# A change to a kernel

A Trainium2 kernel in raw Bass. Each change is traced through the code before it is run; then its result is given, and at the end why.

## The inputs

From the reference program:

~~~python
D_MODEL = 1024
BATCH = 1
SEQ = 256
DEPTH = 1
HEAD_DIM = 64
Q_BLOCK = 128
N_BRANCH = 4
BRANCH_WIDTH = 256
MOBA_HEADS = 4
MOBA_BLOCK = 256
MOBA_TOPK = 3
DIFF_HEADS = 4
DIFF_QK_DIM = 32
DIFF_V_DIM = 2 * DIFF_QK_DIM
SB_HEADS = 4
SWA_Q_HEADS = 4
SWA_KV_HEADS = 2
SWA_WINDOW = 128
REL_BUCKETS = 32
REL_MAX_DIST = 128
N_BIAS_HEADS = MOBA_HEADS + DIFF_HEADS + SWA_Q_HEADS
N_GROUPS = 4
EXPERTS_PER_GROUP = 8
N_EXPERTS = N_GROUPS * EXPERTS_PER_GROUP
EXPERT_TOPK = 2
D_EXPERT = 512
MOE_BLOCK = 128
NORM_EPS = 1e-6
MOBA_COLS = 3 * MOBA_HEADS * HEAD_DIM
DIFF_COLS = DIFF_HEADS * (4 * DIFF_QK_DIM + DIFF_V_DIM)
SB_COLS = 3 * SB_HEADS * HEAD_DIM
SWA_COLS = (SWA_Q_HEADS + 2 * SWA_KV_HEADS) * HEAD_DIM
IN_COLS = MOBA_COLS + DIFF_COLS + SB_COLS + SWA_COLS
kernel_name = "hybrid_gated_moba_diff_stickbreak_swa_hmoe"
_drawn_inputs = setup_inputs
def setup_inputs(seed: int = 0) -> dict:
    key = jax.random.key(seed)
    ks = jax.random.split(key, 24)
    def nrm(k, shape, scale):
        return jax.random.normal(k, shape, jnp.float32) * scale
    return {
        "x": nrm(ks[0], (BATCH, SEQ, D_MODEL), 1.0),
        "rel_bias": nrm(ks[1], (REL_BUCKETS, N_BIAS_HEADS), 0.5),
        "g_mix": 1.0 + nrm(ks[2], (DEPTH, D_MODEL), 0.02),
        "w_in": nrm(ks[3], (DEPTH, D_MODEL, IN_COLS), D_MODEL ** -0.5),
        "diff_lq1": nrm(ks[4], (DEPTH, DIFF_QK_DIM), 0.1),
        "diff_lk1": nrm(ks[5], (DEPTH, DIFF_QK_DIM), 0.1),
        "diff_lq2": nrm(ks[6], (DEPTH, DIFF_QK_DIM), 0.1),
        "diff_lk2": nrm(ks[7], (DEPTH, DIFF_QK_DIM), 0.1),
        "diff_subln": 1.0 + nrm(ks[8], (DEPTH, DIFF_V_DIM), 0.02),
        "swa_sinks": nrm(ks[9], (DEPTH, SWA_Q_HEADS), 1.0),
        "w_gate": nrm(ks[10], (DEPTH, N_BRANCH, D_MODEL, D_MODEL), D_MODEL ** -0.5),
        "w_br": nrm(ks[11], (DEPTH, N_BRANCH, BRANCH_WIDTH, D_MODEL), BRANCH_WIDTH ** -0.5),
        "w_o": nrm(ks[12], (DEPTH, D_MODEL, D_MODEL), D_MODEL ** -0.5),
        "g_ffn": 1.0 + nrm(ks[13], (DEPTH, D_MODEL), 0.02),
        "w_route_group": nrm(ks[14], (DEPTH, D_MODEL, N_GROUPS), D_MODEL ** -0.5),
        "b_route_group": nrm(ks[15], (DEPTH, N_GROUPS), 0.01),
        "w_route_expert": nrm(ks[16], (DEPTH, D_MODEL, N_EXPERTS), D_MODEL ** -0.5),
        "b_route_expert": nrm(ks[17], (DEPTH, N_EXPERTS), 0.01),
        "w1": nrm(ks[18], (DEPTH, N_EXPERTS, D_MODEL, D_EXPERT), D_MODEL ** -0.5),
        "w3": nrm(ks[19], (DEPTH, N_EXPERTS, D_MODEL, D_EXPERT), D_MODEL ** -0.5),
        "w2": nrm(ks[20], (DEPTH, N_EXPERTS, D_EXPERT, D_MODEL), D_EXPERT ** -0.5),
        "g_final": 1.0 + nrm(ks[21], (D_MODEL,), 0.02),
    }
def setup_inputs(seed=0):
    import zlib
    import numpy as np
    out = dict(_drawn_inputs(seed))
    spreads = {}
    factors = {'diff_subln': 9.782,
     'swa_sinks': 45.652,
     'b_route_group': 64.0,
     'b_route_expert': 4.767,
     'g_final': 7.523,
     'g_ffn': 3.242}
    for name, (base, spread) in spreads.items():
        noise = np.random.default_rng([zlib.crc32(name.encode()), seed]).standard_normal(out[name].shape)
        drawn = base * np.exp(spread * noise) if base else spread * noise
        out[name] = jnp.asarray(drawn.astype(out[name].dtype))
    for name, factor in factors.items():
        out[name] = (out[name] * factor).astype(out[name].dtype)
    return out
~~~

## The kernel

This version passes the check below. Parts that the changes do not touch are left out, as marked.

~~~python
from contextlib import ExitStack
# ... lines 2 to 7 stand in the diff
AX = mybir.AxisListType.X
P = 128
TOK = 256
NT = TOK // P
D = 1024
KD = D // P
HD = 64
EPS = 1e-6
BANK = 512
NEG = 1.0e30
C_ID, C_GE, C_LT, C_ONE, C_SLOT, C_IOTA, C_DIAG = 0, 128, 256, 384, 512, 576, 608
C_EPS, C_UNIT, C_W = 992, 993, 994
CAP = 64
NG, EPG = 4, 8
NE = NG * EPG
DE = 512
CE = DE // P
# ... lines 25 to 31 stand in the diff
LOOPS = 4
MAP = 3 * P
TILE_COLS = [(0, P), (P, MAP)]
A_, B_, C_BR, D_ = range(4)
QK = dict(Aq=0, Ak=2, Bq1=4, Bq2=5, Bk1=6, Bk2=7, Cq=8, Ck=10, Dq=12, Dk=14)
V_AT = [0, 256, 512, 768]
LAM_INIT = 0.2
def projection_blocks():
    s64, s32 = HD ** -0.5, 32 ** -0.5
    out = []
    out += [(0, 128 * i, "T", i, (-s64 if i < 2 else 1.0)) for i in range(4)]
    out += [(1, 0, "V", (A_, t), 1.0) for t in range(NT)]
    out += [(1, 256, "T", 4, -s32), (1, 384, "T", 5, -s32)]
    out += [(2, 0, "T", 6, 1.0), (2, 128, "T", 7, 1.0)]
    out += [(2, 256, "V", (B_, t), 1.0) for t in range(NT)]
# ... lines 47 to 53 stand in the diff
    ends = [max(i for i, b in enumerate(blocks) if b[0] == u) + 1 for u in range(6)]
    stream = [("in", u, 0) for u in range(6)] + [("gate", 0, 0), ("gate", 0, 1)]
    for b in range(1, 4):
# ... lines 57 to 65 stand in the diff
            size = 4
            for n in shape[1:]:
                size *= n
            if offset is None:
                offset = at[0]
                at[0] += (size + 31) // 32 * 32
            return nc.alloc_sbuf_tensor_at(name, list(shape), dt, offset=offset)
        sem = lambda name: ctx.enter_context(nc.semaphore(name))
        bank = [ctx.enter_context(nc.psum_tensor(f"bank{i}", [P, BANK], F32)) for i in range(8)]
# ... lines 75 to 81 stand in the diff
        gmix = place("gmix", [P, KD])
        gffn = place("gffn", [P, KD])
        sub = place("sub", [P, HD])
        sinks = place("sinks", [P, 4])
        nsink = place("nsink", [P, 4])
        lqk = place("lqk", [P, 2, 2, 32])
        lam = place("lam", [P, 8])
        ss = place("ss", [P, 2])
        rs = place("rs", [P, 2])
        nm = place("nm", [P, 2, 2, 2])
        lsum = place("lsum", [P, 2, 2, 2])
        esink = place("esink", [P, 2, 2])
# ... lines 94 to 105 stand in the diff
        bmask = place("bmask", [12, MAP], offset=shared + 7168 + 64 + 1536)
        dvec = place("dvec", [12, MAP], offset=shared + 7168 + 64 + 3072)
        at[0] = ring_at
        qk = place("qk", [P, 16, TOK])
        bias = place("bias", [P, 12, TOK])
        prob0 = place("prob0", [P, 2, MAP])
        prob = (prob0, prob1)
        assert at[0] <= ring_at + 8 * UNIT
        at[0] = shared
        xT = place("xT", [P, KD, P])
# ... lines 116 to 124 left out
        eg = place("eg", [P, NT, NG])
# ... lines 126 to 131 left out
        asg = place("asg", [P, NT, NE])
        gate = place("gate", [P, NT, NE])
# ... lines 134 to 138 left out
        assert at[0] <= ring_at
        dram_vec = nc.dram_tensor("dram_vec", (12, MAP), F32, kind="Internal").ap()
        ident = cst[:, C_ID:C_ID + P]
        at_or_after = cst[:, C_GE:C_GE + P]
        before = cst[:, C_LT:C_LT + P]
        ones = cst[:, C_ONE:C_ONE + P]
        slot_no = cst[:, C_SLOT:C_SLOT + CAP]
# ... lines 146 to 156 stand in the diff
        main, over = moe_sems("moe"), moe_sems("over")
        s_over_unit = [sem(f"s_over_unit{i}") for i in range(PAIR_UNITS)]
        s_over_slot = sem("s_over_slot")
        def arrived(eng, unit):
            eng.wait_ge(s_unit[unit % RING1], 16 * (unit // RING1 + 1))
        def slot_of(n):
            return (n + FIRST) % RING
        def unit_value(n, i=0):
            k = slot_of(n)
            first = (k - FIRST) % RING
            return i * (16 * PAIR_UNITS * STEP // RING) + 16 * (slot_uses[k] + (n - first) // RING + 1)
# ... lines 168 to 171 left out
        def expert_source(r, expert):
            w = (a["w1"], a["w3"], a["w2"])[r // 2]
            e = expert + r % 2
            rows = CE if r >= 4 else KD
# ... lines 176 to 180 left out
        def _(sp):
            for t in range(NT):
                sp.dma_start(x[:, t, :], a["x"][0, t * P:(t + 1) * P, :]).then_inc(s_x[t], 16)
            sp.dma_start(cst[:], a["constants"]).then_inc(s["cst"], 16)
            sp.dma_start(gmix[:], a["g_mix"][0].rearrange("(p k) -> p k", k=KD)).then_inc(s["small"], 16)
            sp.dma_start(relb[:], a["rel_bias"]).then_inc(s["small"], 16)
            sp.dma_start(onehot[:], a["bucket_onehot"]).then_inc(s["small"], 16)
            sp.dma_start(bmask[:], a["bias_mask"]).then_inc(s["small"], 16)
            for i, n in enumerate(("diff_lq1", "diff_lk1", "diff_lq2", "diff_lk2")):
                sp.dma_start(lqk[:, i // 2, i % 2, :], a[n][0].partition_broadcast(P)).then_inc(s["small"], 16)
            sp.dma_start(sub[:], a["diff_subln"][0].partition_broadcast(P)).then_inc(s["small"], 16)
            sp.dma_start(sinks[:], a["swa_sinks"][0].partition_broadcast(P)).then_inc(s["small"], 16)
            def released(u):
                kind, i, n = stream[u]
                if kind == "in":
                    sp.wait_ge(s["proj"], ends[i])
                elif kind == "gate":
                    sp.wait_ge(s["gate"], 4 * i + 2 * n + 2)
# ... lines 199 to 205 stand in the diff
                if u >= RING1:
                    released(u - RING1)
                dst = units[u % RING1]
# ... lines 209 to 215 stand in the diff
                elif kind == "br":
                    src = a["w_br"][0, i].rearrange("(c p) n -> p c n", p=P)
                    dst = dst[:, 0:2 * D].rearrange("p (c n) -> p c n", c=2)
                else:
                    src = w_o[:, :, BANK * i:BANK * (i + 1)]
                    dst = dst[:].rearrange("p (k n) -> p k n", k=KD)
                sp.dma_start(dst, src).then_inc(s_unit[u % RING1], 16)
            def load_expert_unit(n, i=0, loop=False):
                if n < RING and not loop:
# ... lines 225 to 230 stand in the diff
                    sp.wait_ge(*free_of(n - RING, i))
                p, r = divmod(n, PAIR_UNITS)
                sp.dma_start(unit_view(slot_of(n), r), expert_source(r, (i * STEP + p) * 2)).then_inc(s_unit[slot_of(n)], 16)
            head = 2 * PAIR_UNITS
            for n in range(head):
                load_expert_unit(n)
            span = STEP * PAIR_UNITS
            with sp.Fori(0, LOOPS) as i:
# ... lines 239 to 242 left out
            sp.wait_ge(s["flag"], 1)
            crowded = sp.value_load(flag[0:1, 0:1])
            with sp.If(crowded > CAP):
                sp.wait_ge(main["Y"], 2 * PAIRS)
                with sp.Fori(0, BLOCKS - 1) as b:
                    with sp.Fori(0, PAIRS) as p:
                        sp.wait_ge(over["comb"], b * PAIRS + p + 1)
                        for r in range(PAIR_UNITS):
                            sp.dma_start(unit_view(r, r), expert_source(r, p * 2)).then_inc(s_over_unit[r], 16)
                sp.wait_ge(over["comb"], (BLOCKS - 1) * PAIRS + 1)
            sp.wait_ge(main["comb"], PAIRS)
            for t in range(NT):
                sp.wait_ge(s["fx"], t + 1)
                sp.dma_start(out[0, t * P:(t + 1) * P, :], x[:, t, :]).then_inc(s["stored"], 16)
            sp.wait_ge(s["stored"], 16 * NT)
        @block.gpsimd
        def _(pool):
            pool.wait_ge(s["dvec"], 1)
# ... lines 261 to 266 stand in the diff
        def _(act):
            chain = [0]
            def link(ins):
                chain[0] += 1
                ins.then_inc(s["chain_a"], 1)
                act.wait_ge(s["chain_a"], chain[0])
            act.dma_start(gffn[:], a["g_ffn"][0].rearrange("(p k) -> p k", k=KD)).then_inc(s["wr"], 16)
            act.dma_start(wr[:, :, 0:NG], a["w_route_group"][0].rearrange("(p k) n -> p k n", k=KD)).then_inc(s["wr"], 16)
            act.dma_start(wr[:, :, NG:], a["w_route_expert"][0].rearrange("(p k) n -> p k n", k=KD)).then_inc(s["wr"], 16)
            act.dma_start(rbias[:, 0:NG], a["b_route_group"][0].partition_broadcast(P)).then_inc(s["wr"], 16)
            act.dma_start(rbias[:, NG:], a["b_route_expert"][0].partition_broadcast(P)).then_inc(s["wr"], 16)
            def root(n, src, scale, dst, done):
                act.wait_ge(s["sums"], n)
                nc.scalar.activation(dst, src, ACT.Sqrt, bias=eps, scale=scale).then_inc(done, 1)
            act.wait_ge(s["cst"], 16)
            for t in range(NT):
                root(t + 1, ss[:, t:t + 1], 1.0 / D, rs[:, t:t + 1], s["rms"])
            act.wait_ge(s["lamx"], 1)
            nc.scalar.activation(lam[:, 2:4], lam[:, 0:2], ACT.Exp).then_inc(s["lame"], 1)
            def block_out(i):
                unit, col, kind, to, scale = blocks[i]
                src = bank[i % 8][:, 0:TOK]
                if kind in "TK":
                    return qk[:, to, :], src, scale
# ... lines 291 to 300 stand in the diff
                pr = prob[par]
                if b == D_:
                    act.wait_ge(s["norm"], h + 1)
                    for t in range(NT):
                        nc.scalar.activation(esink[:, par, t:t + 1], sinks[:, h:h + 1], ACT.Exp,
# ... lines 306 to 308 left out
                if b == C_BR:
                    link(nc.scalar.activation(pr[:, 1, :], pr[:, 0, :], ACT.Abs))
                    link(nc.scalar.activation(pr[:, 1, :], pr[:, 1, :], ACT.Exp, scale=-1.0))
                    return
                for mp in range(2 if b == B_ else 1):
                    for t, (c0, c1) in enumerate(TILE_COLS):
                        last = nc.scalar.activation(pr[:, mp, c0:c1], pr[:, mp, c0:c1], ACT.Exp, scale=-1.0,
                                                    bias=nm[:, par, mp, t:t + 1], accum_out=lsum[:, par, mp, t:t + 1])
                last.then_inc(s["maps"] if b == B_ else s["probs"], 1)
            def keys_on_rows(st):
                if st >= 1:
                    act.wait_ge(s["pv"], st)
                if st // 4 == C_BR:
                    act.wait_ge(s["dd"], st % 4 + 1)
                    nc.scalar.activation(pT[:], prob[st % 2][:, 0, :], ACT.Exp).then_inc(s["pt"], 1)
                else:
                    act.wait_ge(s["ptps"], st + 1)
                    nc.scalar.activation(pT[:], bank[2][:, 0:MAP], ACT.Copy).then_inc(s["pt"], 1)
            exponentials(0)
            for st in range(16):
# ... lines 329 to 331 left out
                    keys_on_rows(st)
                if ahead:
                    exponentials(ahead)
                if b == C_BR:
                    keys_on_rows(st)
# ... lines 337 to 342 stand in the diff
                    act.wait_ge(s["mrg"], 4 * (b - 1) + h + 1)
                nc.scalar.activation(sig[:, t, n * BANK:(n + 1) * BANK], bank[4 + st % 2][:], ACT.Tanh,
                                     scale=0.5).then_inc(s["tanh"], 1)
                if st == 7:
# ... lines 347 to 356 stand in the diff
            nc.scalar.activation(eg[:], ge[:], ACT.Exp).then_inc(s["e2"], 1)
            act.wait_ge(s["eg"], 2)
            nc.scalar.activation(m[:, 6, :], m[:, 5, :], ACT.Exp).then_inc(s["e2"], 1)
            def experts(z, p, first=False):
# ... lines 361 to 367 left out
                nc.scalar.activation(hidT[:].rearrange("p c q -> p (c q)"), bank[4][:], ACT.Copy).then_inc(z["hT"], 1)
# ... lines 369 to 371 left out
                nc.scalar.activation(y[:, 0:BANK], bank[6][:], ACT.Copy).then_inc(z["y0"], 1)
# ... lines 373 to 391 left out
        def _(dve):
# ... lines 393 to 397 left out
            def squares(t, junk):
                nc.vector.tensor_tensor_reduce(out=junk, in0=x[:, t, :], in1=x[:, t, :], scale=1.0, scalar=0.0,
                                               op0=ALU.mult, op1=ALU.add, accum_out=ss[:, t:t + 1]).then_inc(s["sums"], 1)
            def normalise(t, n, done):
                dve.wait_ge(s["rms"], n)
                link(nc.vector.reciprocal(rs[:, t:t + 1], rs[:, t:t + 1]))
                nc.vector.tensor_scalar(hk[:, t, :, :], x[:, t, :].rearrange("p (q k) -> p k q", k=KD),
                                        rs[:, t:t + 1], None, ALU.mult).then_inc(done, 1)
            def scaled(dst, src, g, done):
                nc.vector.tensor_tensor(dst, src, g.unsqueeze(2).broadcast_to([P, 2, TOK]), ALU.mult).then_inc(done, 1)
            for t in range(NT):
                dve.wait_ge(s_x[t], 16)
                squares(t, hk[:, t].rearrange("p k q -> p (k q)"))
            for t in range(NT):
                normalise(t, t + 1, s["hk"])
            dve.wait_ge(s["small"], 16 * 10)
# ... lines 414 to 422 stand in the diff
            link(nc.vector.tensor_scalar(nsink[:], sinks[:], -1.0, None, ALU.mult))
            dve.wait_ge(s["lame"], 1)
            link(nc.vector.tensor_tensor(lam[:, 4:5], lam[:, 3:4], lam[:, 2:3], ALU.subtract))
            link(nc.vector.tensor_scalar(lam[:, 5:6], lam[:, 4:5], -LAM_INIT, None, ALU.add))
            neg_lam = lam[:, 5:6]
            def block_out(i):
                unit, col, kind, to, scale = blocks[i]
                src = bank[i % 8][:, 0:TOK]
                if kind in "TK":
                    return qk[:, to, :], src, scale
# ... lines 433 to 442 stand in the diff
                    keys = bias[:, table, 127::-1] if t == 0 else bias[:, table, 255::-1]
                    last = nc.vector.tensor_tensor_reduce(out=prob[par][:, mp, c0:c1], in0=src[:, c0:c1], in1=keys,
                                                          scale=1.0, scalar=4.0 * NEG, op0=ALU.add, op1=ALU.min,
                                                          accum_out=nm[:, par, mp, t:t + 1])
                return last
            def front(st):
# ... lines 449 to 451 left out
                if st >= 2:
                    dve.wait_ge(s["pt"], st - 1)
# ... lines 454 to 456 left out
                elif b == C_BR:
# ... lines 458 to 484 left out
            def log_weights(st):
                pr = prob[st % 2]
                dve.wait_ge(s["ptps"], st + 1)
                nc.vector.tensor_tensor(pr[:, 0, :], pr[:, 0, :], bank[2][:, 0:MAP], ALU.subtract).then_inc(s["dd"], 1)
            def head_output(st):
                b, h = divmod(st, 4)
                par = st % 2
                if b in (A_, D_):
# ... lines 493 to 496 left out
                    dve.wait_ge(s["pv"], st + 1)
# ... lines 498 to 500 left out
                else:
                    dve.wait_ge(s["pv"], st + 1)
                    last = nc.vector.tensor_copy(o[:, :, h * HD:(h + 1) * HD],
                                                 bank[3][:, 0:P].rearrange("p (t d) -> p t d", t=NT))
                last.then_inc(s["oev"], 1)
            def head_norms():
                heads = o[:].rearrange("p t (h d) -> p (t h) d", d=HD)
                dve.wait_ge(s["oev"], 8)
# ... lines 509 to 511 left out
                nc.vector.tensor_reduce(rms, sq, AX, ALU.add).then_inc(s["bsq"], 1)
                dve.wait_ge(s["brms"], 1)
                link(nc.vector.reciprocal(rms, rms))
                link(nc.vector.tensor_tensor(heads, heads, rms.unsqueeze(2).broadcast_to([P, 8, HD]), ALU.mult))
                nc.vector.tensor_tensor(heads, heads, sub[:].unsqueeze(1).broadcast_to([P, 8, HD]),
                                        ALU.mult).then_inc(s["ob"], 1)
            def turned(b):
                dve.wait_ge(s["oTps"], b + 1)
                if b >= 1:
                    dve.wait_ge(s["br"], 4 * b)
                nc.vector.tensor_copy(oT[:].rearrange("p c t -> p (c t)"), bank[7][:]).then_inc(s["oTs"], 1)
            def merge(b, j):
# ... lines 524 to 526 left out
                dve.wait_ge(s["br"], 4 * b + j + 1)
                dve.wait_ge(s["tanh"], 4 * b + j + 1)
                to = merged[:, t, cols] if b == 0 else chunk
                gated = nc.vector.scalar_tensor_tensor(out=to, in0=chunk, scalar=1.0, in1=bank[6 + j % 2][:],
                                                       op0=ALU.add, op1=ALU.mult)
                if b == 0:
                    gated.then_inc(s["mrg"], 1)
                else:
                    link(gated)
                    nc.vector.tensor_tensor(merged[:, t, cols], merged[:, t, cols], chunk, ALU.add).then_inc(s["mrg"], 1)
            front(0)
            for st in range(16):
# ... lines 539 to 549 left out
                    softplus(ahead)
                head_output(st)
                if b >= 1:
                    merge(b - 1, h)
                if ahead and ahead // 4 == C_BR and ahead != 8:
# ... lines 555 to 570 stand in the diff
            for t in range(NT):
                normalise(t, NT + t + 1, s["hk2"])
# ... lines 573 to 579 stand in the diff
            t32 = lambda ap: ap.unsqueeze(2).broadcast_to([P, NT, NE])
            iota = lambda n: cst[:, C_IOTA:C_IOTA + n].unsqueeze(1).broadcast_to([P, NT, n])
            dve.wait_ge(s["lg_ps"], 1)
            link(V.tensor_tensor(lg[:], bank[4][:, 0:NT * (NG + NE)].rearrange("p (t n) -> p t n", t=NT),
                                 rbias[:].unsqueeze(1).broadcast_to([P, NT, NG + NE]), ALU.add))
            link(V.tensor_reduce(m[:, 0, :], lg[:, :, 0:NG], AX, ALU.max))
            V.tensor_tensor(ge[:], lg[:, :, 0:NG], t4(m[:, 0, :]), ALU.subtract).then_inc(s["eg"], 1)
            dve.wait_ge(s["eg"], 1)
            link(V.tensor_scalar(cg[:], ge[:], 0.0, -float(NE), ALU.is_equal, ALU.mult))
# ... lines 589 to 591 left out
            dve.wait_ge(s["e2"], 1)
            link(V.tensor_reduce(m[:, 2, :], eg[:], AX, ALU.add))
            link(V.reciprocal(m[:, 2, :], m[:, 2, :]))
            link(V.tensor_scalar(ohg[:], ohg[:], -1.0, NEG, ALU.add, ALU.mult))
# ... lines 596 to 609 left out
            V.tensor_tensor(asg[:], oh1[:], oh2[:], ALU.add).then_inc(s["asg"], 1)
            V.tensor_tensor(m[:, 5, :], m[:, 4, :], m[:, 3, :], ALU.subtract).then_inc(s["eg"], 1)
            dve.wait_ge(s["e2"], 2)
# ... lines 613 to 633 left out
            def weighted(z, p, pair, first=False):
# ... lines 635 to 637 left out
                V.tensor_tensor(pickw[:].rearrange("p t (g s) -> p t g s", g=2),
                                pick[:].rearrange("p t (g s) -> p t g s", g=2),
                                gate[:, :, bass.ds(2 * pair, 2)].unsqueeze(3).broadcast_to([P, NT, 2, CAP]),
                                ALU.mult).then_inc(z["Pw"], 1)
            def gathered(z, p, first=False):
                for half in range(2):
                    dve.wait_ge(z["gat"], 2 * p + half + 1)
                    if not first:
                        dve.wait_ge(z["B"], p)
                    V.tensor_tensor(xT[:, 4 * half:4 * half + 4, :],
                                    bank[6 + half][:].rearrange("p (k q) -> p k q", k=4),
                                    gffn[:, 4 * half:4 * half + 4].unsqueeze(2).broadcast_to([P, 4, P]),
                                    ALU.mult).then_inc(z["xT"], 1)
            def hidden(z, p, first=False):
# ... lines 652 to 655 left out
                V.tensor_tensor(hid[:], sg[:].rearrange("p (q c) -> p c q", c=CE),
                                bank[5][:].rearrange("p (q c) -> p c q", c=CE), ALU.mult).then_inc(z["hid"], 1)
            def outputs(z, p, first=False):
# ... lines 659 to 661 left out
                V.tensor_copy(pickT[:].rearrange("p t q -> p (t q)"), bank[5][:, 0:TOK]).then_inc(z["ST"], 1)
                dve.wait_ge(z["Y"], 2 * p + 2)
                V.tensor_copy(y[:, BANK:], bank[7][:]).then_inc(z["y1"], 1)
# ... lines 665 to 704 left out
            for t in range(NT):
                dve.wait_ge(s["rms"], 2 * NT + t + 1)
                link(V.reciprocal(rs[:, t:t + 1], rs[:, t:t + 1]))
                V.scalar_tensor_tensor(out=x[:, t, :], in0=x[:, t, :], scalar=rs[:, t:t + 1], in1=gfin[:],
                                       op0=ALU.mult, op1=ALU.mult).then_inc(s["fx"], 1)
        @block.tensor
        def _(pe):
            mm = nc.tensor.matmul
            def transpose_rows(src, done):
                for j in range(4):
                    for kk in range(2):
                        for t in range(NT):
                            c = kk * TOK + t * P
                            last = nc.tensor.transpose(bank[j][:, c:c + P], src(t, 2 * j + kk), ident)
                    last.then_inc(done, 1)
            pe.wait_ge(s["small"], 16 * 10)
            mm(bank[7][0:12, 0:MAP], relb[:], onehot[:], start=True, stop=True).then_inc(s["tr1"], 1)
# ... lines 722 to 750 stand in the diff
            pe.wait_ge(s["projD"], nb // 2)
            def qk_rows(b, h):
                half = slice((h % 2) * HD, (h % 2) * HD + HD)
                if b == A_:
                    return [(QK["Aq"] + h // 2, QK["Ak"] + h // 2, half)]
                if b == B_:
                    rows = slice(32 * h, 32 * h + 32)
                    return [(QK["Bq1"], QK["Bk1"], rows), (QK["Bq2"], QK["Bk2"], rows)]
                if b == C_BR:
                    return [(QK["Cq"] + h // 2, QK["Ck"] + h // 2, half)]
                return [(QK["Dq"] + h // 2, QK["Dk"] + h // 2, half)]
            def scores(st):
# ... lines 763 to 766 left out
                for i, (qb, kb, r) in enumerate(maps):
                    dst = bank[i if b == B_ else st % 2]
                    if b == C_BR:
                        mm(dst[:, 0:TOK], qk[r, kb, 0:P], qk[r, qb, :], start=True, stop=True)
                        last = mm(dst[:, TOK:MAP], qk[r, kb, P:TOK], qk[r, qb, P:TOK], start=True, stop=True)
                    else:
                        mm(dst[:, 0:P], qk[r, qb, 0:P], qk[r, kb, 0:P], start=True, stop=True)
                        last = mm(dst[:, P:MAP], qk[r, qb, P:TOK], qk[r, kb, :], start=True, stop=True)
                last.then_inc(s["scores"], 1)
# ... lines 776 to 790 stand in the diff
                pe.wait_ge(s["probs"], st + 1)
                if st >= 1:
                    pe.wait_ge(s["pt"], st)
                if st // 4 == C_BR:
                    mm(bank[2][:, 0:MAP], at_or_after, prob[st % 2][:, 1, :], start=True, stop=False, skip_group_check=True)
                    last = mm(bank[2][:, P:TOK], ones, prob[st % 2][:, 1, TOK:MAP], start=False, stop=True,
# ... lines 797 to 801 left out
                last.then_inc(s["ptps"], 1)
            def values(st):
                b, h = divmod(st, 4)
                pe.wait_ge(s["pt"], st + 1)
                if st >= 1:
                    pe.wait_ge(s["oev"], st)
# ... lines 808 to 810 left out
                mm(bank[3][:, HD:2 * HD], pT[:, TOK:MAP], vv[:, 1, c:c + HD], start=False, stop=True).then_inc(s["pv"], 1)
            def turn(b):
                if b == B_:
                    pe.wait_ge(s["ob"], 1)
                pe.wait_ge(s["oev"], 4 * b + 4)
                if b >= 1:
                    pe.wait_ge(s["mrg"], 4 * b)
# ... lines 818 to 821 left out
                last.then_inc(s["oTps"], 1)
            def branch(b, j):
                n, t = divmod(j, 2)
                unit = where[("br", b, 0)]
                w = units[unit % RING1][:, 0:2 * D].rearrange("p (c n) -> p c n", c=2)
                arrived(pe, unit)
                pe.wait_ge(s["oTs"], b + 1)
                if 4 * b + j >= 2:
                    pe.wait_ge(s["mrg"], 4 * b + j - 1)
# ... lines 831 to 833 left out
                last.then_inc(s["br"], 1)
# ... lines 835 to 844 left out
                values(st)
                if b >= 1:
                    branch(b - 1, h)
            turn(3)
            for j in range(4):
# ... lines 850 to 866 stand in the diff
            pe.wait_ge(s["h2T"], 4)
            pe.wait_ge(s["wr"], 16 * 5)
# ... lines 869 to 875 stand in the diff
            mm(bank[5][:, 0:NE], before, asg[:, 0, :], start=True, stop=True)
            mm(bank[5][:, NE:2 * NE], ones, asg[:, 0, :], start=True, stop=False)
            mm(bank[5][:, NE:2 * NE], before, asg[:, 1, :], start=False, stop=True)
            mm(bank[5][:, 2 * NE:3 * NE], ones, asg[:, 0, :], start=True, stop=False)
            mm(bank[5][:, 2 * NE:3 * NE], ones, asg[:, 1, :], start=False, stop=True).then_inc(s["pos"], 1)
            pe.wait_ge(s["flag"], 1)
            def gather(z, p, first=False):
# ... lines 883 to 886 left out
                for half in range(2):
                    for k in range(4 * half, 4 * half + 4):
                        c = (k % 4) * P
                        for t in range(NT):
                            last = mm(bank[6 + half][:, c:c + P], hk[:, t, k, :], pick[:, t, :],
                                      start=(t == 0), stop=(t == NT - 1))
                    last.then_inc(z["gat"], 1)
            def up(z, p, slots, here, first=False):
                pe.wait_ge(z["xT"], 2 * p + 2)
                for w in range(2):
                    if not first:
                        pe.wait_ge((z["hT"], z["ST"])[w], p)
# ... lines 899 to 915 left out
            def down(z, p, slots, here):
                pe.wait_ge(z["hT"], p + 1)
# ... lines 918 to 1014 left out
~~~

## The check

Each version is built for the chip and then run in the instruction-level simulator with its race detector on. The run must end, and the outputs must be finite and agree with the reference within bounds. A version can fail by a data race, a semaphore race, a deadlock, NaN or inf, wrong values, a read of memory that it has not written, or a refusal by the build. The simulator fills memory that was never written with NaN and refuses most reads of bytes that still belong to an earlier tile.

## Change 1, to the kernel above

~~~diff
--- before.py
+++ after.py
@@ -2,6 +2,7 @@
 import concourse.bass as bass
 from concourse import mybir
 F32 = mybir.dt.float32
+F32R = mybir.dt.float32r
 I32 = mybir.dt.int32
 ALU = mybir.AluOpType
 ACT = mybir.ActivationFunctionType
@@ -25,7 +26,8 @@
 PAIRS = NE // 2
 BLOCKS = TOK // CAP
 UNIT = 4096
-RING, RING1 = 9, 7
+RING, RING1 = 9, 5
+FIRST = 7
 PAIR_UNITS = 6
 PEEL = 2
 STEP = 3
@@ -47,7 +49,7 @@
     out += [(3, 128 * i, "T", 8 + i, (s64 if i < 2 else 1.0)) for i in range(4)]
     out += [(4, 0, "V", (C_BR, t), 1.0) for t in range(NT)]
     out += [(4, 256, "T", 12, -s64), (4, 384, "T", 13, -s64)]
-    out += [(5, 0, "K", 14, 1.0), (5, 64, "K", 15, 1.0), (5, 128, "W", None, 1.0)]
+    out += [(5, 0, "T", 14, 1.0), (5, 128, "T", 15, 1.0), (5, 384, "W", None, 1.0)]
     return out
 def hybrid_decoder_layer(nc, a, out):
     blocks = projection_blocks()
@@ -57,9 +59,9 @@
         stream += [("gate", b, 0), ("br", b - 1, 0), ("gate", b, 1)]
     stream += [("br", 3, 0), ("wo", 0, 0), ("wo", 1, 0)]
     slot_uses = [sum(u % RING1 == s for u in range(len(stream))) for s in range(RING)]
-    slot_uses[7] = slot_uses[8] = 0
+    slot_uses = [n if k < RING1 else 0 for k, n in enumerate(slot_uses)]
     where = {x: u for u, x in enumerate(stream)}
-    FIRST = len(stream) % RING1
+    split = [x for x in stream if x[0] != "br"]
     with ExitStack() as ctx:
         at = [16512]
         def place(name, shape, dt=F32, offset=None):
@@ -75,7 +77,9 @@
         cst = place("cst", [P, C_W])
         x = place("x", [P, NT, D])
         hk = place("hk", [P, NT, KD, P])
-        hT = place("hT", [P, KD, TOK])
+        hT_at = at[0]
+        hT_hi = place("hT_hi", [P, KD, TOK], F32R)
+        h2T = place("h2T", [P, KD, TOK], offset=hT_at)
         merged = hk[:].rearrange("p t k q -> p t (k q)")
         wr = place("wr", [P, KD, NG + NE])
         rbias = place("rbias", [P, NG + NE])
@@ -94,12 +98,15 @@
         shared = at[0]
         ring_at = 229344 - RING * UNIT * 4
         units = [place(f"unit{s}", [P, UNIT], offset=ring_at + 4 * UNIT * ((s + 2) % RING)) for s in range(RING)]
+        low = [place(f"low{s}", [P, KD, BANK], F32R, offset=ring_at + 4 * UNIT * ((s + 2) % RING)) for s in range(RING1)]
+        high = [place(f"high{i}", [P, KD, BANK], F32R, offset=ring_at + 4 * UNIT * (RING1 + i + 2)) for i in range(2)]
         vv = place("vv", [P, NT, 896])
         sig = place("sig", [P, NT, D])
         o = place("o", [P, NT, 256])
         oT = place("oT", [P, 2, TOK])
         pT = place("pT", [P, MAP])
         prob1 = place("prob1", [P, 2, MAP])
+        hT_lo = place("hT_lo", [P, KD, TOK], F32R)
         assert at[0] <= ring_at, (at[0], ring_at)
         relb = place("relb", [32, 12], offset=shared + 7168)
         onehot = place("onehot", [32, MAP], offset=shared + 7168 + 64)
@@ -146,11 +153,42 @@
         eps = cst[:, C_EPS:C_EPS + 1]
         unit1 = cst[:, C_UNIT:C_UNIT + 1]
         names = """cst small wr late scratch biasT hk tr1 dvec lamx lame proj projA projD scores sread norm probs maps logs
-            ptps dd pt gate tanh pv oev bsq brms ob oTps oTs br mrg mTps mTA mTD wo h2ps h2T lg_ps eg sums e2 asg
+            ptps dd pt gate tanh pv oev bsq brms ob oTps oTs br mrg mTps mTh mTl hTh hTl high low wo h2ps h2T lg_ps eg sums e2 asg
             pos flag fx stored chain_a chain_d rms hk2"""
         s = {n: sem("s_" + n) for n in names.split()}
         s_x = [sem(f"s_rows{t}") for t in range(NT)]
         s_unit = [sem(f"s_unit{i}") for i in range(RING)]
+        def parts(xi, half):
+            u = where[split[xi]]
+            ks = slice(4 * half, 4 * half + 4)
+            w = units[u % RING1][:].rearrange("p (k n) -> p k n", k=KD)[:, ks, :]
+            hi, lo = high[xi % 2][:, ks, :], low[u % RING1][:, ks, :]
+            if split[xi] != ("in", 5, 0):
+                return [(w, hi, lo)]
+            out = []
+            for kv in range(2):
+                twice = lambda ap: ap[:, :, kv * P:(kv + 1) * P].rearrange("p k (g d) -> p k g d", g=2)
+                src = w[:, :, TOK + kv * HD:TOK + (kv + 1) * HD].unsqueeze(2).broadcast_to([P, 4, 2, HD])
+                out.append((src, twice(hi), twice(lo)))
+            return out + [(w[:, :, 384:], hi[:, :, 384:], lo[:, :, 384:])]
+        def part_free(eng, xi):
+            if xi >= 2:
+                kind, i, n = split[xi - 2]
+                if kind == "in":
+                    eng.wait_ge(s["proj"], ends[i])
+                else:
+                    eng.wait_ge(s["gate"], 4 * i + 2 * n + 2)
+        def high_part(act, xi, half):
+            arrived(act, where[split[xi]])
+            part_free(act, xi)
+            for w, hi, lo in parts(xi, half):
+                last = nc.scalar.activation(hi, w, ACT.Copy)
+            last.then_inc(s["high"], 1)
+        def low_part(eng, ops, xi, half):
+            eng.wait_ge(s["high"], 2 * xi + half + 1)
+            for w, hi, lo in parts(xi, half):
+                last = ops.tensor_tensor(lo, w, hi.bitcast(F32), ALU.subtract)
+            last.then_inc(s["low"], 1)
         def moe_sems(tag):
             ns = "P Pw gat xT A B sg hid hTp STp hT ST Y y0 y1 comb".split()
             return {n: sem(f"s_{tag}_{n}") for n in ns}
@@ -199,7 +237,7 @@
                 elif kind == "br":
                     sp.wait_ge(s["br"], 4 * i + 4)
                 else:
-                    sp.wait_ge(s["wo"], 3 + i)
+                    sp.wait_ge(s["wo"], 4)
             w_in = a["w_in"][0].rearrange("(p k) n -> p k n", k=KD)
             w_o = a["w_o"][0].rearrange("(p k) n -> p k n", k=KD)
             for u, (kind, i, n) in enumerate(stream):
@@ -209,7 +247,7 @@
                 if kind == "in":
                     wide = min(BANK, 2816 - BANK * i)
                     src = w_in[:, :, BANK * i:BANK * i + wide]
-                    dst = dst[:].rearrange("p (k n) -> p k n", k=KD)[:, :, 0:wide]
+                    dst = dst[:].rearrange("p (k n) -> p k n", k=KD)[:, :, BANK - wide:]
                 elif kind == "gate":
                     src = a["w_gate"][0, i].rearrange("(p k) n -> p k n", k=KD)[:, :, BANK * n:BANK * (n + 1)]
                     dst = dst[:].rearrange("p (k n) -> p k n", k=KD)
@@ -225,6 +263,8 @@
                     k = slot_of(n)
                     if k < RING1:
                         released(max(u for u in range(len(stream)) if u % RING1 == k))
+                    elif k < FIRST:
+                        sp.wait_ge(s["wo"], 4)
                     else:
                         sp.wait_ge(s["pv"], 16)
                 else:
@@ -261,6 +301,9 @@
             pool.dma_start(dram_vec, dvec[:]).then_inc(s["scratch"], 16)
             pool.wait_ge(s["scratch"], 16)
             pool.dma_start(bias[:], bass.AP(dram_vec.tensor, 0, [[1, P], [MAP, 12], [1, TOK]])).then_inc(s["biasT"], 16)
+            for xi in (14, 15):
+                for half in range(2):
+                    low_part(pool, nc.gpsimd, xi, half)
             pool.wait_ge(s["hk2"], NT)
             pool.dma_start(gfin[:], a["g_final"].partition_broadcast(P)).then_inc(s["late"], 16)
         @block.scalar
@@ -291,10 +334,23 @@
                 if kind == "V":
                     return vv[:, to[1], V_AT[to[0]]:V_AT[to[0]] + 256], src, scale
                 return vv[:, :, V_AT[3]:V_AT[3] + P], src.rearrange("p (t n) -> p t n", t=NT), scale
-            for i in range(0, len(blocks), 2):
-                act.wait_ge(s["proj"], i + 1)
-                dst, src, scale = block_out(i)
-                nc.scalar.activation(dst, src, ACT.Copy, scale=scale).then_inc(s["projA"], 1)
+            for j in range(4):
+                act.wait_ge(s["tr1"], j + 2)
+                for k in (2 * j, 2 * j + 1):
+                    last = nc.scalar.activation(hT_hi[:, k, :], bank[j][:, (k % 2) * TOK:(k % 2 + 1) * TOK], ACT.Copy,
+                                                scale=gmix[:, k:k + 1])
+                last.then_inc(s["hTh"], 1)
+            for xi in range(2):
+                for half in range(2):
+                    high_part(act, xi, half)
+            for u in range(6):
+                for i in range(ends[u - 1] if u else 0, ends[u]):
+                    if i % 2 == 0:
+                        act.wait_ge(s["proj"], i + 1)
+                        dst, src, scale = block_out(i)
+                        nc.scalar.activation(dst, src, ACT.Copy, scale=scale).then_inc(s["projA"], 1)
+                for half in range(2):
+                    high_part(act, u + 2, half)
             def exponentials(st):
                 b, h = divmod(st, 4)
                 par = st % 2
@@ -337,6 +393,8 @@
                 if ahead and ahead // 4 == C_BR:
                     l = prob[ahead % 2][:, 1, :]
                     nc.scalar.activation(l, l, ACT.Ln, bias=unit1).then_inc(s["logs"], 1)
+                if st >= 2:
+                    high_part(act, 8 + (st - 2) // 2, st % 2)
                 n, t = divmod(h, 2)
                 act.wait_ge(s["gate"], st + 1)
                 if b >= 1:
@@ -347,10 +405,12 @@
                     act.wait_ge(s["bsq"], 1)
                     nc.scalar.activation(lsum[:].rearrange("p a b t -> p (a b t)"), lsum[:].rearrange("p a b t -> p (a b t)"),
                                          ACT.Sqrt, bias=eps, scale=1.0 / HD).then_inc(s["brms"], 1)
-            for j in range(0, 4, 2):
+            for half in range(2):
+                high_part(act, 15, half)
+            for j in range(4):
                 act.wait_ge(s["mTps"], j + 1)
-                nc.scalar.activation(hT[:, 2 * j:2 * j + 2, :].rearrange("p k t -> p (k t)"), bank[j][:],
-                                     ACT.Copy, scale=0.5).then_inc(s["mTA"], 1)
+                nc.scalar.activation(hT_hi[:, 2 * j:2 * j + 2, :].rearrange("p k t -> p (k t)"), bank[j][:],
+                                     ACT.Copy, scale=0.5).then_inc(s["mTh"], 1)
             for t in range(NT):
                 root(NT + t + 1, ss[:, t:t + 1], 1.0 / D, rs[:, t:t + 1], s["rms"])
             act.wait_ge(s["eg"], 1)
@@ -414,9 +474,15 @@
             dve.wait_ge(s["tr1"], 1)
             nc.vector.tensor_tensor(dvec[:], bank[7][0:12, 0:MAP], bmask[:], ALU.add).then_inc(s["dvec"], 1)
             for j in range(4):
-                dve.wait_ge(s["tr1"], j + 2)
-                scaled(hT[:, 2 * j:2 * j + 2, :], bank[j][:].rearrange("p (k t) -> p k t", k=2),
-                       gmix[:, 2 * j:2 * j + 2], s["hk"])
+                dve.wait_ge(s["hTh"], j + 1)
+                for k in (2 * j, 2 * j + 1):
+                    last = nc.vector.scalar_tensor_tensor(out=hT_lo[:, k, :], in0=bank[j][:, (k % 2) * TOK:(k % 2 + 1) * TOK],
+                                                          scalar=gmix[:, k:k + 1], in1=hT_hi[:, k, :].bitcast(F32),
+                                                          op0=ALU.mult, op1=ALU.subtract)
+                last.then_inc(s["hTl"], 1)
+            for xi in range(2):
+                for half in range(2):
+                    low_part(dve, nc.vector, xi, half)
             link(nc.vector.tensor_tensor(lqk[:, :, 0, :], lqk[:, :, 0, :], lqk[:, :, 1, :], ALU.mult))
             nc.vector.tensor_reduce(lam[:, 0:2], lqk[:, :, 0, :], AX, ALU.add).then_inc(s["lamx"], 1)
             link(nc.vector.tensor_scalar(sub[:], sub[:], 1.0 - LAM_INIT, None, ALU.mult))
@@ -433,10 +499,14 @@
                 if kind == "V":
                     return vv[:, to[1], V_AT[to[0]]:V_AT[to[0]] + 256], src, scale
                 return vv[:, :, V_AT[3]:V_AT[3] + P], src.rearrange("p (t n) -> p t n", t=NT), scale
-            for i in range(1, len(blocks), 2):
-                dve.wait_ge(s["proj"], i + 1)
-                dst, src, scale = block_out(i)
-                nc.vector.tensor_scalar(dst, src, scale, None, ALU.mult).then_inc(s["projD"], 1)
+            for u in range(6):
+                for i in range(ends[u - 1] if u else 0, ends[u]):
+                    if i % 2:
+                        dve.wait_ge(s["proj"], i + 1)
+                        dst, src, scale = block_out(i)
+                        nc.vector.tensor_scalar(dst, src, scale, None, ALU.mult).then_inc(s["projD"], 1)
+                for half in range(2):
+                    low_part(dve, nc.vector, u + 2, half)
             dve.wait_ge(s["biasT"], 16)
             def biased(par, mp, src, table):
                 for t, (c0, c1) in enumerate(TILE_COLS):
@@ -555,16 +625,20 @@
                     softplus(ahead)
                 if st == 7:
                     head_norms()
+                if 2 <= st < 14:
+                    low_part(dve, nc.vector, 8 + (st - 2) // 2, st % 2)
             turned(3)
             for j in range(4):
                 merge(3, j)
-            for j in range(1, 4, 2):
-                dve.wait_ge(s["mTps"], j + 1)
-                nc.vector.tensor_scalar(hT[:, 2 * j:2 * j + 2, :].rearrange("p k t -> p (k t)"), bank[j][:], 0.5, None,
-                                        ALU.mult).then_inc(s["mTD"], 1)
+            for j in range(4):
+                dve.wait_ge(s["mTh"], j + 1)
+                pair = slice(2 * j, 2 * j + 2)
+                nc.vector.scalar_tensor_tensor(out=hT_lo[:, pair, :].rearrange("p k t -> p (k t)"), in0=bank[j][:],
+                                               scalar=0.5, in1=hT_hi[:, pair, :].bitcast(F32).rearrange("p k t -> p (k t)"),
+                                               op0=ALU.mult, op1=ALU.subtract).then_inc(s["mTl"], 1)
             for t in range(NT):
                 for n in range(2):
-                    dve.wait_ge(s["wo"], 2 * t + n + 1)
+                    dve.wait_ge(s["wo"], 2 * n + t + 1)
                     cols = slice(n * BANK, (n + 1) * BANK)
                     link(nc.vector.tensor_tensor(x[:, t, cols], x[:, t, cols], bank[4 + 2 * t + n][:], ALU.add))
                 squares(t, hk[:, t].rearrange("p k q -> p (k q)"))
@@ -573,7 +647,7 @@
             dve.wait_ge(s["wr"], 16 * 5)
             for j in range(4):
                 dve.wait_ge(s["h2ps"], j + 1)
-                scaled(hT[:, 2 * j:2 * j + 2, :], bank[j][:].rearrange("p (k t) -> p k t", k=2),
+                scaled(h2T[:, 2 * j:2 * j + 2, :], bank[j][:].rearrange("p (k t) -> p k t", k=2),
                        gffn[:, 2 * j:2 * j + 2], s["h2T"])
             V = nc.vector
             t4 = lambda ap: ap.unsqueeze(2).broadcast_to([P, NT, NG])
@@ -722,29 +796,32 @@
             pe.wait_ge(s["cst"], 16)
             pe.wait_ge(s["hk"], NT)
             transpose_rows(lambda t, k: hk[:, t, k, :], s["tr1"])
-            pe.wait_ge(s["hk"], NT + 4)
+            def three(dst, a_hi, a_lo, b_hi, b_lo, first, last):
+                mm(dst, a_hi, b_hi, start=first, stop=False)
+                mm(dst, a_hi, b_lo, start=False, stop=False)
+                return mm(dst, a_lo, b_hi, start=False, stop=last)
+            pe.wait_ge(s["hTl"], 4)
             pe.wait_ge(s["dvec"], 1)
             for i, (u, col, kind, to, scale) in enumerate(blocks):
-                arrived(pe, u)
-                w = units[u][:].rearrange("p (k n) -> p k n", k=KD)
+                hi, lo = high[u % 2], low[u % RING1]
                 if i >= 8:
                     pe.wait_ge((s["projA"], s["projD"])[i % 2], (i - 8) // 2 + 1)
                 dst = bank[i % 8]
-                for k in range(KD):
-                    go = dict(start=(k == 0), stop=(k == KD - 1))
-                    if kind == "T":
-                        last = mm(dst[:, 0:TOK], w[:, k, col:col + P], hT[:, k, :], **go)
-                    elif kind == "K":
-                        for g in range(2):
-                            last = mm(dst[g * HD:(g + 1) * HD, 0:TOK], w[:, k, col:col + HD], hT[:, k, :], **go)
-                    elif kind == "V":
-                        t = to[1]
-                        last = mm(dst[:, 0:TOK], hT[:, k, t * P:(t + 1) * P], w[:, k, col:col + TOK], **go)
-                if kind == "W":
-                    for t in range(NT):
-                        for k in range(KD):
-                            last = mm(dst[:, t * P:(t + 1) * P], hT[:, k, t * P:(t + 1) * P], w[:, k, col:col + P],
-                                      start=(k == 0), stop=(k == KD - 1))
+                tiles = range(NT) if kind == "W" else [to[1] if kind == "V" else None]
+                for t in tiles:
+                    for k in range(KD):
+                        pe.wait_ge(s["low"], 2 * u + k // 4 + 1)
+                        go = (k == 0, k == KD - 1)
+                        if kind == "T":
+                            c = slice(col, col + P)
+                            last = three(dst[:, 0:TOK], hi[:, k, c], lo[:, k, c], hT_hi[:, k, :], hT_lo[:, k, :], *go)
+                        else:
+                            rows = slice(t * P, (t + 1) * P)
+                            wide = P if kind == "W" else TOK
+                            to_cols = slice(t * P, (t + 1) * P) if kind == "W" else slice(0, TOK)
+                            c = slice(col, col + wide)
+                            last = three(dst[:, to_cols], hT_hi[:, k, rows], hT_lo[:, k, rows], hi[:, k, c], lo[:, k, c],
+                                         *go)
                 last.then_inc(s["proj"], 1)
             nb = len(blocks)
             pe.wait_ge(s["projA"], (nb + 1) // 2)
@@ -776,15 +853,15 @@
             def gate_half(st, half):
                 b, h = divmod(st, 4)
                 n, t = divmod(h, 2)
-                unit = where[("gate", b, n)]
-                w = units[unit % RING1][:].rearrange("p (k n) -> p k n", k=KD)
-                if half == 0:
-                    arrived(pe, unit)
-                    if st >= 2:
-                        pe.wait_ge(s["tanh"], st - 1)
+                xi = split.index(("gate", b, n))
+                hi, lo = high[xi % 2], low[where[split[xi]] % RING1]
+                pe.wait_ge(s["low"], 2 * xi + half + 1)
+                if half == 0 and st >= 2:
+                    pe.wait_ge(s["tanh"], st - 1)
+                rows = slice(t * P, (t + 1) * P)
                 for k in range(4 * half, 4 * half + 4):
-                    last = mm(bank[4 + st % 2][:], hT[:, k, t * P:(t + 1) * P], w[:, k, :],
-                              start=(k == 0), stop=(k == KD - 1))
+                    last = three(bank[4 + st % 2][:], hT_hi[:, k, rows], hT_lo[:, k, rows], hi[:, k, :], lo[:, k, :],
+                                 k == 0, k == KD - 1)
                 if half:
                     last.then_inc(s["gate"], 1)
             def middle(st):
@@ -850,17 +927,17 @@
                 branch(3, j)
             pe.wait_ge(s["mrg"], 16)
             transpose_rows(lambda t, k: merged[:, t, :].rearrange("p (q k) -> p k q", k=KD)[:, k, :], s["mTps"])
-            pe.wait_ge(s["mTA"], 2)
-            pe.wait_ge(s["mTD"], 2)
             pe.wait_ge(s["tanh"], 16)
-            for t in range(NT):
-                for n in range(2):
-                    unit = where[("wo", n, 0)]
-                    w = units[unit % RING1][:].rearrange("p (k n) -> p k n", k=KD)
-                    arrived(pe, unit)
+            for n in range(2):
+                xi = split.index(("wo", n, 0))
+                hi, lo = high[xi % 2], low[where[split[xi]] % RING1]
+                for t in range(NT):
+                    rows = slice(t * P, (t + 1) * P)
                     for k in range(KD):
-                        last = mm(bank[4 + 2 * t + n][:], hT[:, k, t * P:(t + 1) * P], w[:, k, :],
-                                  start=(k == 0), stop=(k == KD - 1))
+                        pe.wait_ge(s["mTl"], k // 2 + 1)
+                        pe.wait_ge(s["low"], 2 * xi + k // 4 + 1)
+                        last = three(bank[4 + 2 * t + n][:], hT_hi[:, k, rows], hT_lo[:, k, rows], hi[:, k, :], lo[:, k, :],
+                                     k == 0, k == KD - 1)
                     last.then_inc(s["wo"], 1)
             pe.wait_ge(s["hk2"], NT)
             transpose_rows(lambda t, k: hk[:, t, k, :], s["h2ps"])
@@ -869,7 +946,7 @@
             R = NG + NE
             for t in range(NT):
                 for k in range(KD):
-                    last = mm(bank[4][:, t * R:(t + 1) * R], hT[:, k, t * P:(t + 1) * P], wr[:, k, :],
+                    last = mm(bank[4][:, t * R:(t + 1) * R], h2T[:, k, t * P:(t + 1) * P], wr[:, k, :],
                               start=(k == 0), stop=(k == KD - 1))
             last.then_inc(s["lg_ps"], 1)
             pe.wait_ge(s["asg"], 1)
~~~

### Trace

1. The diff in order.
 - F32R is added. `RING1` goes 7→5 and `FIRST` is fixed at 7.
 - The last projection unit uses T/T/W blocks at columns 0, 128 and 384. `slot_uses` is rebuilt, and `split` lists the non-branch units.
 - `hT` becomes `hT_hi` with alias `h2T`. New buffers are `low{s}`, `high{i}` and `hT_lo`.
 - Semaphores mTA and mTD go; mTh, mTl, hTh, hTl, high and low come.
 - New helpers are `parts`, `part_free`, `high_part` and `low_part`.
 - SP: wo release is now 4, the short unit is right-aligned, and slots 5 and 6 wait wo.
 - Pool: `low_part` for xi 14 and 15.
 - ACT: an hTh loop, high parts between the projection copies, one per step from st 2, and a new merged-transpose copy.
 - DVE: an hTl loop, low parts, and the wo order.
 - PE: three-term matmuls, low waits, and wo with n outermost.

2. Space. The start is 16512. `cst` takes 4000 and x, hk, hT_hi take 24576, giving 45088. `wr` 1152 and `rbias` 160 give 46400. The small tensors add 32+32+256+32+32+512+32+5·32 = 1088, so `shared` = 47488. Then vv 7168, sig 8192, o 2048, oT 2048, pT 1536, prob1 3072 and hT_lo 8192 give 79744. `ring_at` = 229344−147456 = 81888, so the assertion holds.

3. Do `high` and `low` overlap live data? `low{s}` is at ring position s+2, the same bytes as `units[s]`. `high` is at positions 7 and 8, ending at 229344. qk, bias and prob0 sit in positions 0 and 1. All of these are disjoint, apart from the intended in-place low.

4. Unit ("in",5,0): `wide` = 256, so the DMA fills columns 256..511. K sources are 256..319 and 320..383, duplicated into 0..127 and 128..255. W stays at 384..511. Blocks read columns 0, 128 and 384, so every column read is written, and no destination overlaps a later source.

5. Slots. The stream has 20 units and each of slots 0..4 has four uses. Expert n=0 goes to slot 7 and n=2 to slot 0 (`released(15)`, br≥12). n=7 and n=8 go to slots 5 and 6 after wo≥4, which follows all PE reads of `high`. `unit_value` starts slots 5..8 at zero uses. Consistent.

6. Is `s["low"]`, incremented by DVE and Pool, a semaphore race? DVE makes 28 increments (xi 0..13), the last at st 13. Pool waits high≥29, made by ACT at st 14 after `exponentials(15)`, which waits `s["norm"]` 4. That increment appears to belong to DVE's `front(15)`, after the DVE low part of st 13. The norm increment line is left out; the printed wait points to order.

7. ACT now reads `gmix` with no wait on small. It first executes `act.wait_ge(s["tr1"], j + 2)`, and PE reached tr1 only after `pe.wait_ge(s["small"], 16 * 10)`. Those bytes are in place.

8. Who releases whom at the start of the projection phase? DVE's order after the change:
 - `dve.wait_ge(s["tr1"], 1)` and the dvec write;
 - for j = 0..3, `dve.wait_ge(s["hTh"], j + 1)` and the hT_lo writes;
 - `low_part` for xi 0 and 1, waiting high 1..4;
 - the lqk product, and then `nc.vector.tensor_reduce(lam[:, 0:2], ...).then_inc(s["lamx"], 1)`.

 Before the change that first loop waited only on PE's tr1.

9. ACT's order, from the printed unchanged lines and the hunk:
 - the two `root` calls (sums 1 and 2, available early);
 - `act.wait_ge(s["lamx"], 1)`;
 - the Exp of lam, incrementing lame;
 - the definition of `block_out`, which issues nothing;
 - the new loop `for j in range(4): act.wait_ge(s["tr1"], j + 2)` ... `last.then_inc(s["hTh"], 1)`;
 - the `high_part` calls.

10. Question: can hTh reach 1 before lamx reaches 1? ACT is one in-order queue, and the only hTh increment printed lies after its wait on lamx≥1. The only lamx increment printed is DVE's reduce, after DVE's wait on hTh≥1. With both at 0, ACT stands at lamx≥1 and DVE at hTh≥1. Neither moves, whatever the timing.

11. Could another engine break the ring? PE finishes tr1 = 5 (one from relb, four transposes) and then stands at `pe.wait_ge(s["hTl"], 4)`, which needs DVE. Pool makes its bias DMA and waits high≥29. SP loads units 0..4 and stands at `released(0)`, proj≥4. None increments lamx or hTh. The part of ACT's body between the roots and the new loop is printed without a gap apart from `block_out`, so no left-out line supplies the increment.

12. Remaining places, briefly.
 - Projection: block i≥8 always belongs two units after block i−8, which ACT and DVE copy out before preparing that later unit.
 - High reuse at step st needs gate≥st for even st, already waited at st−1.
 - Arrival of u14 needs br≥4, from PE step 7, before ACT's st 10; u18 needs br≥8, from step 11, before st 14.
 - wo: PE order (n,t) gives counts 1,2,3,4 for (0,0),(0,1),(1,0),(1,1), and DVE waits 2n+t+1. Agreed.
 - hT_hi and hT_lo are rewritten only after mTps, behind all gate matmuls in PE order.
 - Bank use by ACT then DVE on bank j is ordered by hTh and mTh.
 - The three-term sum omits only lo·lo, which is tiny.

13. Weighing. No space, column or slot fault was found, and the two-engine `low` semaphore appears ordered. The ring between lamx and hTh is certain on every schedule and is met before the first projection. It needs no data and no timing. The forecast is that ACT, DVE, PE, SP and Pool all stop waiting, a deadlock.

Verdict before the run: it deadlocks (chance of passing: 2 in 100).

### Result

The version deadlocked.

~~~text
DeadlockException: Deadlock detected!
simulate(): machine quiescent with 33 timeline(s) still parked — deadlock:
  core 0 I-144: parked on SemWait { wait: SyncWait { sync_type: semaphore, id: 111, ant_name: Some("s_proj"), wait_mode: sem_ge_imm, wait_value: Some(4), wait_reg: None }, receive_overhead_ns: 0 }
  core 0 I-1695: parked on SemWait { wait: SyncWait { sync_type: semaphore, id: 138, ant_name: Some("s_hTl"), wait_mode: sem_ge_imm, wait_value: Some(4), wait_reg: None }, receive_overhead_ns: 12 }
  core 0 I-381: parked on SemWait { wait: SyncWait { sync_type: semaphore, id: 139, ant_name: Some("s_high"), wait_mode: sem_ge_imm, wait_value: Some(29), wait_reg: None }, receive_overhead_ns: 35 }
  core 0 I-403: parked on SemWait { wait: SyncWait { sync_type: semaphore, id: 109, ant_name: Some("s_lamx"), wait_mode: sem_ge_imm, wait_value: Some(1), wait_reg: None }, receive_overhead_ns: 8 }
[cut]
~~~

## Trying a fix

Step 10 found this fault. In the message ACT's `s_lamx` 1 is half of that ring; `s_hTl` 4 (PE), `s_high` 29 (Pool) and `s_proj` 4 (SP) wait behind it. DVE's `hTh` line is not in the printed part, which is cut.

~~~diff
--- before.py
+++ after.py
@@ -474,4 +474,6 @@
             dve.wait_ge(s["tr1"], 1)
             nc.vector.tensor_tensor(dvec[:], bank[7][0:12, 0:MAP], bmask[:], ALU.add).then_inc(s["dvec"], 1)
+            link(nc.vector.tensor_tensor(lqk[:, :, 0, :], lqk[:, :, 0, :], lqk[:, :, 1, :], ALU.mult))
+            nc.vector.tensor_reduce(lam[:, 0:2], lqk[:, :, 0, :], AX, ALU.add).then_inc(s["lamx"], 1)
             for j in range(4):
                 dve.wait_ge(s["hTh"], j + 1)
@@ -484,6 +486,4 @@
                 for half in range(2):
                     low_part(dve, nc.vector, xi, half)
-            link(nc.vector.tensor_tensor(lqk[:, :, 0, :], lqk[:, :, 0, :], lqk[:, :, 1, :], ALU.mult))
-            nc.vector.tensor_reduce(lam[:, 0:2], lqk[:, :, 0, :], AX, ALU.add).then_inc(s["lamx"], 1)
             link(nc.vector.tensor_scalar(sub[:], sub[:], 1.0 - LAM_INIT, None, ALU.mult))
             link(nc.vector.tensor_scalar(nsink[:], sinks[:], -1.0, None, ALU.mult))
~~~

The product and the reduce need only `lqk`, already covered by DVE's wait on `small`. DVE now raises `lamx` before waiting on `hTh`, so ACT reaches its `hTh` loop. No count or space changes. What the deadlock hid is the risk: the `low` semaphore raised by DVE and Pool, whose order rests partly on left-out lines, and the three-term sums. The later waits, recounted, agree, so passing is likely. Chance of passing: 83 in 100.

The patched version passed the check.

The run confirms that the product and the reduce could move ahead of the `hTh` loop and that no second fault showed in the simulator; the patched version was not run on a chip. This is a cure: DVE now raises `lamx` without needing anything from the new loop. ACT's `hT_hi` copies still wait for that reduce, which their data does not need. By the code, moving ACT's `lamx` wait and Exp below both its `hTh` loop and its `high_part` calls for xi 0 and 1, but ahead of its loop over `u`, would also serve. Directly below the `hTh` loop they would still deadlock, because the unpatched DVE waits for `high` 1 to 4 before its reduce and ACT would stand at `lamx` ahead of those `high_part` calls.

## Why change 1 failed

The deciding rule comes from the code: each engine's stream passes its waits in order. In the passing kernel the early `lamx` wait was harmless, because DVE's loop waited only on `tr1`, for which PE needs nothing from ACT beyond the two `root` calls that stand ahead of that wait. The Trainium skill's PSUM page calls the ScalarE and VectorE queues strict FIFO, so a chip would hang too (not run).

The trace in hindsight. The forecast of a deadlock was right. Step 10 decided it, with steps 8 and 9 giving the two orders and step 11 closing the other exits. Recounted and holding: 79744 against 81888 bytes, 20 stream units, four uses for each of slots 0 to 4, 28 DVE increments of `low`. Step 6 rests on the left-out `norm` increment, and the failing run never got that far. The patched version's pass, with those lines unchanged, settles this doubt and the remaining places of step 12 for the simulator only.

To carry over. When a producer on one engine is split so that another engine must first supply a part, list every older wait standing ahead of the new increment on that other engine, and check whether its increment now lies behind the new wait, directly or through a third engine.
